# A change to a kernel

A Trainium2 kernel in Tile. Each change is traced through the code before it is run; then its result is given, and at the end why.

## The inputs

From the reference program:

~~~python
D_MODEL = 1024
BATCH = 1
SEQ = 512
DEPTH = 1
GRID_W = 64
D_MIX = D_MODEL
EPS = 1e-6
CONV_W = 256
CONV_K = 3
NA_HEADS = 4
NA_DH = 64
NA_W = NA_HEADS * NA_DH
NA_KH = 8
NA_KW = 16
GDN_HEADS = 4
GDN_DK = 128
GDN_DV = 128
GDN_W = GDN_HEADS * GDN_DV
GDN_CONV_K = 3
GDN_CHUNK = 64
GDN_QKV = 2 * GDN_HEADS * GDN_DK + GDN_W
IN_SPLITS = (CONV_W, CONV_W, CONV_W, NA_W, NA_W, NA_W, GDN_QKV, GDN_W, 2 * GDN_HEADS, 2 * GDN_HEADS)
D_IN = 3 * CONV_W + 3 * NA_W + GDN_QKV + GDN_W + 4 * GDN_HEADS
N_GROUPS = 4
EXPERTS_PER_GROUP = 8
N_EXPERTS = N_GROUPS * EXPERTS_PER_GROUP
TOP_K = 2
D_EXPERT = 512
MOE_BLOCK = 256
CHUNK = 64
HEAD_DIM = 64
N_HEADS_FOX = 8
N_HEADS_CHUNK = 8
WIDTH_FOX = N_HEADS_FOX * HEAD_DIM
WIDTH_CHUNK = N_HEADS_CHUNK * HEAD_DIM
LEFT_CHUNKS = 8
BAND_CHUNKS = LEFT_CHUNKS + 1
REL_CLIP = 128
Q_BLOCK = 128
D_FF = 2816
CONV_WIDTH = 3
LN_EPS = 1e-5
N_MOD = 6
PROJ_COLS = sum(PROJ_SIZES)
_drawn_inputs = setup_inputs
def setup_inputs(seed=0):
    out = dict(first_inputs(seed))
    for name, value in second_inputs(seed + 1).items():
        if name != "x":
            out[name + "_2"] = value
    return out
def setup_inputs(seed=0):
    import zlib
    import numpy as np
    out = dict(_drawn_inputs(seed))
    spreads = {}
    factors = {'norm_mix_w': 4.857,
     'norm_ffn_w': 15.078,
     'na_rpb': 50.373,
     'gdn_a_log': 2.99,
     'gdn_norm_w': 41.841,
     'router_group_b': 64.0,
     'router_expert_b': 64.0,
     'rel_bias_2': 5.837,
     'conv_b_2': 8.0,
     'b_ada_2': 6.537,
     'ln1_b_2': 5.416,
     'ln2_b_2': 5.681}
    for name, (base, spread) in spreads.items():
        noise = np.random.default_rng([zlib.crc32(name.encode()), seed]).standard_normal(out[name].shape)
        drawn = base * np.exp(spread * noise) if base else spread * noise
        out[name] = __import__('jax').numpy.asarray(drawn.astype(out[name].dtype))
    for name, factor in factors.items():
        out[name] = (out[name] * factor).astype(out[name].dtype)
    return out
~~~

## The kernel

This version passes the check below. Parts that the changes do not touch are left out, as marked.

~~~python
import math
from contextlib import ExitStack, contextmanager
import concourse.bass as bass
import concourse.tile as tile
from concourse import bass_utils, mybir
from concourse._compat import with_exitstack
F32 = mybir.dt.float32
F32R = mybir.dt.float32r
BF16 = mybir.dt.bfloat16
I32 = mybir.dt.int32
AF = mybir.ActivationFunctionType
OP = mybir.AluOpType
AX = mybir.AxisListType
P = 128
T = 512
D = 1024
KT = D // P
NTT = T // P
NEG = -1.0e30
CAP = 64
NE = 32
NS, NS2, NS3 = 3, 5, 2
XLAG = 2
NPRE = 4
NOV = 2
NSG = NE - NPRE - NOV
NB = NSG + 2 * NOV
# ... lines 28 to 39 stand in the diff
SHARE = 3
WB = 4
LEAD = 12.0
LA = 4
AE = (0, 0, 1, 1)
QB, PTB, NCB = 10, 4, 4
NR = T // CAP - 1
NW = 3
# ... lines 48 to 76 left out
NROW = _n
_CM = {n: i for i, n in enumerate(("LT", "GT", "LE", "GE", "L16", "L32", "L64"))}
NCM = len(_CM)
class Plan:
    def __init__(self):
        self.st, self.now, self.at = [], 0.0, {}
    def add(self, prio, gen, after=0.0):
        self.st.append([prio, len(self.st), self.now + after, gen, ()])
        self.st.sort(key=lambda s: s[:2])
    def done(self, name, after=0.0):
        self.at[name] = self.now + after
    def run(self):
        while self.st:
            best, soon = None, 1e9
            for s in self.st:
                if any(n not in self.at for n in s[4]):
                    continue
                r = max([s[2]] + [self.at[n] for n in s[4]])
                if r <= self.now:
                    best = s
                    break
                soon = min(soon, r)
            if best is None:
                assert soon < 1e9, [(s[0], s[4]) for s in self.st]
                self.now = soon
                continue
            c = next(best[3], None)
            if c is None:
                self.st.remove(best)
            elif isinstance(c[0], str):
                best[4], best[2] = c, self.now
            else:
                self.now += c[0]
                best[2], best[4] = self.now + c[1], ()
def run_all(*gens):
    for g in gens:
        for _ in g:
            pass
@with_exitstack
def kernel_body(ctx: ExitStack, tc: tile.TileContext, a: dict, out, dbg=None, stop=99):
    nc = tc.nc
    PSUM = bass.MemoryType.PSUM
    def open_pool(name, stack=None, **kw):
        s = ExitStack() if stack is None else stack
        return s, s.enter_context(tc.tile_pool(name=name, bufs=1, reuse_waits="tile", **kw))
    const = ctx.enter_context(tc.tile_pool(name="const", bufs=1))
    stream = ctx.enter_context(tc.tile_pool(name="stream", bufs=NS))
    ps = ctx.enter_context(tc.tile_pool(name="ps", bufs=8, space=PSUM))
    small = ctx.enter_context(tc.tile_pool(name="small", bufs=3))
    dpool = ctx.enter_context(tc.tile_pool(name="rows_dram", bufs=1, space=bass.MemoryType.DRAM))
    uid = [0]
    def nm(s):
        uid[0] += 1
        return f"{s}_{uid[0]}"
# ... lines 131 to 137 stand in the diff
            n *= x
        v = t[:, :n]
        if len(src.shape) == 4:
            v = v.rearrange("p (a b c) -> p a b c", a=src.shape[1], b=src.shape[2])
        elif len(src.shape) == 3:
            v = v.rearrange("p (a b) -> p a b", a=src.shape[1])
        nc.sync.dma_start(v, src)
        return v
    def mm(o, l, r, start, stop):
        nc.tensor.matmul(o, l, r, start=start, stop=stop)
    def stt(o, i0, s, i1, op0, op1, **kw):
        return nc.vector.scalar_tensor_tensor(o, i0, s, i1, op0=op0, op1=op1, **kw)
    def tt(o, i0, i1, op, eng=None):
        (eng or nc.vector).tensor_tensor(o, i0, i1, op)
    def ts_(o, i0, s1, s2, op0, op1=None, eng=None):
        if op1 is None:
            (eng or nc.vector).tensor_scalar(o, i0, s1, None, op0=op0)
        else:
            (eng or nc.vector).tensor_scalar(o, i0, s1, s2, op0=op0, op1=op1)
    def f32v(x):
        return x.bitcast(F32)
# ... lines 159 to 163 left out
    def in_order(chain=True, ENG=ENG):
        traced = nc.cur_bb.bb.instructions
        last = traced[-1]
        yield
        n = next(k for k in reversed(range(len(traced))) if traced[k] is last) + 1
        prev = {}
# ... lines 170 to 185 left out
    rows = const.tile([P, NROW], F32, name="rows")
    ident = const.tile([P, P], F32, name="ident")
    ones = const.tile([P, P], F32, name="ones")
# ... lines 189 to 193 left out
    def col(n, i=None, w=1):
        s, e = _COLS[n]
        return cols[:, s:e] if i is None else cols[:, s + i:s + i + w]
# ... lines 197 to 199 left out
    def bc_rows(colv, n=NTT):
        o = bank()
        for j in range(n):
            nc.tensor.transpose(o[:, j * P:(j + 1) * P], colv[:, j:j + 1].to_broadcast([P, P]), ident)
        return o
    def row_dram(colv, n, pool, scale=1.0):
        tp = bank()
        nc.tensor.transpose(tp[0:n, 0:colv.shape[0]], colv, ident)
        t = pool.tile([n, P], F32, name=nm("rt"))
# ... lines 209 to 212 left out
    class QSum:
        def __init__(self, n):
            self.o, self.i, self.n = bank(), 0, n
# ... lines 216 to 230 left out
    class RunSum:
        def __init__(self, pool, n):
            self.acc = pool.tile([P, T], F32, name=nm("acc"))
            self.prev, self.i, self.n = None, 0, n
# ... lines 235 to 258 left out
        for _ in range(3):
# ... lines 260 to 262 left out
    def split(hi, lo, src, leng=None):
        nc.scalar.copy(hi, src)
        tt(lo, src, f32v(hi), OP.subtract, leng)
    class Act:
        def __init__(self, pool, n, tag, bufs):
            self.hi, self.lo = [], []
            for _ in range(n):
                self.hi.append(pool.tile([P, T], F32R, tag=tag, name=nm(tag), bufs=bufs))
                self.lo.append(pool.tile([P, T], F32R, tag=tag, name=nm(tag), bufs=bufs))
    def wsplit(pool, src, shape, bufs, leng=None):
# ... lines 273 to 282 left out
    def proj_T(wh, wl, act, n, ko=None):
        o = bank()
        ko = ko or range(n)
        for k in ko:
            mm(o, wh[:, k, :], act.hi[k], k == ko[0], False)
            mm(o, wh[:, k, :], act.lo[k], False, False)
            mm(o, wl[:, k, :], act.hi[k], False, k == ko[-1])
        return o
    def proj_N(o, act, wh, wl, k, n):
        for j in range(NTT):
            s = slice(j * P, (j + 1) * P)
            mm(o[j], act.hi[k][:, s], wh, k == 0, False)
            mm(o[j], act.lo[k][:, s], wh, False, False)
            mm(o[j], act.hi[k][:, s], wl, False, k == n - 1)
    def log1p_exp_neg_abs(o, y, pool, tag):
        sh = list(y.shape)
        t1, t2, t3 = [pool.tile(sh, F32, tag=tag + str(n), name=nm("lp"), bufs=1) for n in range(3)]
        stt(t1, y, -1.0, y, OP.mult, OP.max)
        nc.scalar.activation(t1, t1, AF.Exp, scale=-1.0)
        ts_(t2, t1, 2.0, None, OP.add)
        nc.vector.reciprocal(t2, t2)
        tt(t1, t1, t2, OP.mult)
        tt(t2, t1, t1, OP.mult)
        ts_(t3, t2, 1.0 / 17, 1.0 / 15, OP.mult, OP.add)
        for n in (13, 11, 9, 7, 5, 3, 1):
            tt(t3, t3, t2, OP.mult)
# ... lines 309 to 318 stand in the diff
        return wh, wl
    front, adap = open_pool("adap")
    ada_c = {}
    def silu2(o, x, t):
        nc.scalar.activation(t, x, AF.Tanh, scale=0.5)
        stt(o, t, 1.0, x, OP.add, OP.mult)
    def ada_silu(ct, tile_):
# ... lines 326 to 328 left out
    def ada_init(pool, cname):
        ct = pool.tile([P, D], F32, tag="crow", name=nm("crow"))
        nc.sync.dma_start(ct, a[cname].broadcast_to([P, D]))
        ada_c[0] = ct
        return ct
    def ada(pool, wname, mod, b, w=None):
        w = wtile(a[wname][b]) if w is None else w
        for j in range(2):
            sc = pool.tile([P, D], BF16, tag="adascr", name=nm("adascr"))
# ... lines 338 to 359 left out
        def tile(shape, dt, tag=None, name=None, bufs=None):
            return ht(tag or name, dt)
# ... lines 362 to 372 left out
    def begin_front():
# ... lines 374 to 378 left out
        ada_w, wn, nat_w, ws, w0 = {}, {}, {}, {}, {}
# ... lines 380 to 410 left out
        rs = small.tile([P, NTT], F32, tag="rs", name=nm("rs"), bufs=2)
# ... lines 412 to 472 left out
            ada_next.append((wn_, md, b, wtile(a[wn_][b]) if wn_ != "c2" else None))
# ... lines 474 to 476 left out
        for _ in range(n):
# ... lines 478 to 488 left out
    plan = Plan()
# ... lines 490 to 493 left out
    def nat_out():
# ... lines 495 to 503 left out
        for jp in range(2):
            nv = ht("nv").rearrange("p (j f) -> p j f", j=2)
            for i in range(2):
                src = nvd[:, 16 * (2 * jp + i):16 * (2 * jp + i) + 16, :].rearrange("r c f -> c r f")
# ... lines 508 to 534 left out
        nc.scalar.activation(o, src, AF.Copy, scale=taps[1])
# ... lines 536 to 544 left out
    def post_nqk(i, o):
        t = na["qk"[i % 2]][i // 2] = c2("nqk")
        nc.scalar.activation(t.rearrange("p (c r) -> p r c", r=8), o.rearrange("p (r c) -> p r c", r=8), AF.Copy,
                             scale=(1.0 if i % 2 else 0.125))
# ... lines 549 to 555 left out
    def post_kqv2(kind, h, cv):
# ... lines 557 to 571 left out
        sc = 1.0 if kind == 0 else float(P)
# ... lines 573 to 596 left out
    def na_units():
# ... lines 598 to 634 left out
        for h in range(4):
# ... lines 636 to 638 left out
            PT = [ht("PT") for _ in range(4)]
# ... lines 640 to 667 left out
        return bass.AP(tensor=v.tensor, offset=v.offset, ap=[[16 * P + 16, 64], [P, 16], [1, 16]])
# ... lines 669 to 678 left out
    def prep(h):
        C = hs[h]
# ... lines 681 to 742 left out
    def levels(h):
        C = hs[h]
# ... lines 745 to 773 left out
    def scan(h):
        C = hs[h]
        Y = C["Y"]
        yield from need("v%d" % h)
        oN = ht4("oN")
        S = [None, None]
        seen = set()
        for step in range(4):
            W = []
            for d in range(2):
                c = (step, 3 - step)[d]
                b_ = bank()
# ... lines 786 to 813 left out
                    Sn = F1.tile([P, P], F32, tag="S%d" % d, name=nm("S"), bufs=2)
# ... lines 815 to 852 left out
        for g_ in gs:
# ... lines 854 to 872 left out
    def dense():
        nat_out()
        for m, (t, x, y) in enumerate(TILES):
# ... lines 876 to 905 left out
            elif t == "z":
                zs[x] = ht("zs")
                silu2(zs[x], o, zs[x])
                plan.done("z%d" % x, L_R)
            elif t == "g":
                plan.add(PK, kqv(x, y, o))
# ... lines 912 to 915 left out
    def na_all():
        yield from need("m%d" % ORD.rindex("n"))
        yield 0.0, 2.0
        for _ in na_units():
            yield 1.5, L_NA
    with in_order(False, (mybir.EngineType.SP,)):
        for h in range(4):
            plan.add(PH[h], head(h))
        plan.add(PN, na_all())
        plan.add(PD, dense())
        plan.run()
# ... lines 927 to 932 stand in the diff
    stream2 = moe.enter_context(tc.tile_pool(name="stream2", bufs=NS2, reuse_waits="tile"))
    moe, M = open_pool("moe", moe)
    ya, YA = open_pool("ya", side="right")
    yA = Act(YA, KT, "yA", 16)
    for k in KO:
        split(yA.hi[k], yA.lo[k], yf[k] if k < 4 else yg[k - 4])
    class C2:
        @staticmethod
# ... lines 941 to 947 stand in the diff
    G2 = M.tile([P, D], F32, name="G2")
    pat = M.tile([P, 256], F32, name="pat")
    nc.sync.dma_start(pat, a["pat"].broadcast_to([P, 256]))
    m0, M0 = open_pool("moe0")
    wr = M0.tile([P, KT, 64], F32, name="wr")
    nc.sync.dma_start(wr, a["w_r"])
    msk = M0.tile([P, P], F32, name="msk")
    nc.sync.dma_start(msk, a["cmat"][:, 1, :])
    codes = M0.tile([P, NR + 2, NE], F32, name="codes")
    nc.sync.dma_start(codes.rearrange("p r e -> p (r e)"), a["codes"].broadcast_to([P, (NR + 2) * NE]))
    xt = [M.tile([P, 4, T], F32, tag="xs", name=nm("xt"), bufs=2) for _ in range(2)]
# ... lines 959 to 961 left out
    xb = big.rearrange("p a b -> p (a b)").rearrange("p (j f) -> p j f", j=NTT)
# ... lines 963 to 969 left out
    def x1_turn(m):
# ... lines 971 to 973 left out
        for jp in range(2):
            src = tp[:, jp * 256:jp * 256 + 256].rearrange("p (j f) -> p j f", j=2)
# ... lines 976 to 980 left out
    for m in range(KT + XLAG):
# ... lines 982 to 988 left out
        if m == 0:
            with in_order(False):
                sel = M0.tile([P, 36], F32, name="sel")
                tt(sel, ident[:, 0:36], ident[:, 64:100], OP.add)
                stt(ab[:, 8:16], mods[:, 32:40], 1.0, col("nffn"), OP.add, OP.mult)
# ... lines 994 to 999 left out
                nc.sync.dma_start(G2, row_dram(mods[:, 40:48], 8, C2).broadcast_to([P, D]))
# ... lines 1001 to 1004 left out
    rs = small.tile([P, NTT], F32, tag="rs", name=nm("rs"), bufs=2)
    rsqrt(rs, xsum.cols(), 1.0 / D, 1e-6)
    if stop <= 2:
        for m in range(KT - XLAG, KT):
            x1_turn(m)
        dump("x1n", xb)
# ... lines 1011 to 1016 stand in the diff
    nc.scalar.copy(pls, pl)
    pt = bank()
    for j in range(NTT):
        mm(pt[:, j * 36:(j + 1) * 36], pls[:, j * P:(j + 1) * P], sel, True, True)
    lg = M0.tile([P, NTT, 36], F32, name="lg")
    tt(lg, pt[:, :144].rearrange("p (j e) -> p j e", j=NTT), rs[:, :, None].to_broadcast([P, NTT, 36]), OP.mult)
# ... lines 1023 to 1030 left out
    def first_max(vals, w, mx, oh):
        nc.vector.tensor_reduce(mx[:, :, 0], vals, axis=AX.X, op=OP.max)
        t = s3("fm", w)
        idx = s3("ix")
# ... lines 1035 to 1057 left out
    nc.vector.tensor_copy(onb, ones)
# ... lines 1059 to 1066 left out
    tt(key, pr_[:, :128].rearrange("p (j e) -> p j e", j=NTT),
       row("e512")[:, None, :].to_broadcast([P, NTT, 32]), OP.add)
    for i, A in enumerate((A1, A2)):
        t = s3("kt", 32)
        tt(t, key, A, OP.mult)
        nc.vector.tensor_reduce(K[:, i, :], t, axis=AX.X, op=OP.add)
    def group(p0):
# ... lines 1074 to 1152 stand in the diff
        tt(eg4, gl, bcl(gmx, 4), OP.subtract)
        nc.scalar.activation(eg4, eg4, AF.Exp)
        nc.vector.tensor_reduce(pg[:, :, 0], eg4, axis=AX.X, op=OP.add)
        nc.vector.reciprocal(pg, pg)
        gt = M.tile([P, 2, NTT], F32, name="gt")
        ex = s3("ex")
        tt(ex, m2, m1, OP.subtract)
        nc.scalar.activation(ex, ex, AF.Exp)
        dn = s3("dn")
        ts_(dn, ex, 1.0, None, OP.add)
        nc.vector.reciprocal(dn, dn)
        tt(gt[:, 0, :], pg[:, :, 0], dn[:, :, 0], OP.mult)
# ... lines 1165 to 1181 stand in the diff
        yield
        tp = bank()
        for k in range(4):
# ... lines 1185 to 1192 stand in the diff
                k = 2 * kh + i
# ... lines 1194 to 1267 stand in the diff
            nc.vector.tensor_copy(cntf, pr_[:, 128:160])
            ones_r = M0.tile([P, NR * NE], F32, name="ones_r")
            nc.vector.memset(ones_r, 1.0)
            where = M0.tile([P, NR + 2, NE], F32, name="where")
            fl = M0.tile([P, NR, NE], F32, name="fl")
            for r in range(NR):
                ts_(fl[:, r, :], cntf, float(CAP * (r + 1)), None, OP.is_gt)
            two, one, nt, no = [M0.tile([P, NE], F32, name="l%d" % i) for i in range(4)]
            nc.vector.tensor_copy(two, fl[:, 0, :])
            nc.vector.memset(two[:, :NPRE], 0.0)
            nc.vector.tensor_tensor_scan(nt, ones_r[:, :NE], two, 0.0, OP.mult, OP.add)
            stt(two, nt, NOV + 0.5, two, OP.is_lt, OP.mult)
            ts_(one, two, -1.0, 1.0, OP.mult, OP.add)
            nc.vector.memset(one[:, :NPRE], 0.0)
            nc.vector.tensor_tensor_scan(no, ones_r[:, :NE], one, 0.0, OP.mult, OP.add)
            ts_(nt, nt, -2.0, float(NSG + 2 * NOV + 1), OP.mult, OP.add)
            tt(nt, nt, two, OP.mult)
            ex1 = M0.tile([P, NE], F32, name="ex1")
            ts_(ex1, no, -float(NSG + 1), 0.0, OP.add, OP.max)
# ... lines 1287 to 1293 left out
            run = M0.tile([P, NR * NE], F32, name="run")
            nc.vector.tensor_tensor_scan(run, ones_r, flf, 0.0, OP.mult, OP.add)
            stt(where[:, 2:, :].rearrange("p r e -> p (r e)"), run, float(NB), flf, OP.add, OP.mult)
            entc = M0.tile([P, 1], F32, name="entc")
            wf_ = where.rearrange("p r e -> p (r e)")
            stt(wf_, wf_, col("pos1"), codes.rearrange("p r e -> p (r e)"), OP.is_equal, OP.mult, accum_out=entc)
            nc.vector.tensor_copy(olist, bc_rows(entc, 1)[:, :P])
            oef = M0.tile([P, P], F32, name="oef")
            ts_(oef, olist, 1.0 / 512, -0.5 + 1.0 / 1024, OP.mult, OP.add)
            nc.vector.tensor_copy(oint[:, 0, :], oef)
            ts_(oint[:, 1, 0:1], run[:, NR * NE - 1:NR * NE], float(NB), None, OP.add)
            for i in range(2):
                r = slice(CAP * i, CAP * i + CAP)
                ts_(kco[r], olist[r, 0:NB].rearrange("p (n i) -> p i n", i=2)[:, i], col("keycol", 0)[r], -512.0 * i,
                    OP.add, OP.add)
            dump("olist", olist)
            dump("oint", oint[:, 0, :])
    def rows_():
# ... lines 1312 to 1356 stand in the diff
        return t
    def mrow(pool, c, n):
        t = pool.tile([P, D], F32, name=nm(n))
        for i in range(2):
            nc.scalar.copy(t[:, i * 512:(i + 1) * 512], bc_rows(c[:, 4 * i:4 * i + 4]))
        return t
    def sc1(n, bufs=4):
        return small.tile([P, 1], F32, tag=n, name=nm(n), bufs=bufs)
    def sqsum(pool, o, y, bias=0.0):
        nc.scalar.activation(pool.tile([P, D], BF16, tag="junk", name=nm("junk"), bufs=1), y, AF.Square, bias=bias,
                             accum_out=o)
    def turned(act, us, A, B, pool, j0=0, share=9):
        n = len(us) * P
        w_ = slice(j0 * P, j0 * P + n)
        for k in NT8:
            tp = bank()[:, :n]
            for j, u in enumerate(us):
                nc.tensor.transpose(tp[:, j * P:(j + 1) * P], u[:, k * P:(k + 1) * P], ident)
            t = pool.tile([P, n], F32, tag="ntmp", name=nm("ntmp"), bufs=3)
            nc.scalar.activation(act.hi[k][:, w_], tp, AF.Identity, scale=A[:, k:k + 1], bias=B[:, k:k + 1])
            ts_(t, tp, A[:, k:k + 1], B[:, k:k + 1], OP.mult, OP.add)
            tt(act.lo[k][:, w_], t, f32v(act.hi[k][:, w_]), OP.subtract, None if k % share == share - 1 else nc.gpsimd)
            yield
# ... lines 1380 to 1398 stand in the diff
        nmu, v, ir2 = sc1("nmu"), sc1("var"), sc1("ir2")
        ts_(nmu, sums[j], 0.0, -1.0 / D, OP.add, OP.mult)
        sqsum(C2, v, us[j], nmu)
        q_ = rx[:, j:j + 1]
        ts_(q_, q_, 1.0 / D, 1e-6, OP.mult, OP.add)
        ts_(ir2, q_, 1e-5, None, OP.mult)
        sums[j] = nmu, v, ir2
    def root(j):
        nmu, v, ir2 = sums[j]
        ts_(v, v, 1.0 / D, ir2, OP.mult, OP.add)
        nc.scalar.activation(v, v, AF.Sqrt)
    def scaled(j):
        nmu, v, _ = sums[j]
        nc.vector.reciprocal(v, v)
        if j % 2:
            ts_(us[j], us[j], nmu, v, OP.add, OP.mult)
        else:
            tt(nmu, nmu, v, OP.mult)
            nc.scalar.activation(us[j], us[j], AF.Identity, scale=v, bias=nmu)
# ... lines 1418 to 1431 left out
            wh = YA.tile([P, 2, 256], F32R, tag="yA", name=nm("v1"), bufs=16)
            wl = YA.tile([P, 2, 256], F32R, tag="yA", name=nm("v1"), bufs=16)
# ... lines 1434 to 1448 left out
    with in_order():
# ... lines 1450 to 1461 left out
        def get(c):
            if c not in tr_:
                if c in "ABD":
                    tr_[c] = v1_mm({"A": [0], "B": [1], "D": [2, 3]}[c])
                else:
                    j0, j1 = {"a": (0, 1), "b": (1, 2), "d": (2, 4)}[c]
                    tr_[c] = turned(hB, us[j0:j1], mods2[:, 8:16], mods2[:, 0:8], BX, j0)
            return tr_[c]
        for c in SEQ1.split():
            if len(c) == 2:
                {"S": lambda t: scatter(*last2, [t]), "B": begin, "M": moments, "R": root, "C": scaled}[c[0]](int(c[1]))
            elif c == "s":
                next(s_, None)
            elif c == "w":
                for i in W2A:
                    w2ahead[i] = w2_split(i)
            else:
                next(get(c), None)
        assert all(next(g_, 0) == 0 for g_ in tr_.values())
    nc.scalar.activation(rx, rx, AF.Sqrt)
# ... lines 1482 to 1487 stand in the diff
    gates = [None] * 16
    cmg = B2.tile([P, 2, P], F32, name="cmg")
    nc.sync.dma_start(cmg, a["cmat"][:, 3:5, :])
    ba, BA = open_pool("BA")
    dmask = BA.tile([P, P], F32, name="dmask")
    ts_(dmask, cmg[:, 1], 1.0, -NEG, OP.subtract, OP.mult)
    qkv = {br: {"q": [None] * 4, "k": [None] * 4} for br in range(2)}
    def proj_v(br):
        vN = qkv[br]["v"] = [B2.tile([P, 512], F32, tag="gate", name=nm("vN"), bufs=NG) if br else
                             BA.tile([P, 512], F32, name=nm("vN")) for _ in range(NTT)]
        if br == 1:
            for hf in range(2):
                for j in range(NTT):
                    nc.scalar.copy(vN[j][:, 256 * hf:256 * hf + 256], v1p[hf][j // 2][:, (j % 2) * 256:(j % 2) * 256 + 256])
            return
        for hf in range(2):
            wv = wtile(a["w_v2"][br, hf])
# ... lines 1505 to 1518 left out
    def proj_qk(br, j):
# ... lines 1520 to 1529 left out
        kh, kl = [t("kh") for _ in range(2)], t("kl")
# ... lines 1531 to 1575 left out
    def attention():
        pend = []
        def finish(x):
            br, hp, hh, i, sp, den, PT, po = x
            w_ = (i + 1) * P
# ... lines 1581 to 1603 left out
        for br in (1, 0):
            q = qkv[br]
            for hp in range(4):
                nb, PT = [], []
                for hh in range(2):
                    h = 2 * hp + hh
                    n_ = BA.tile([P, T], F32, tag="ncb", name=nm("ncb"), bufs=NCB)
                    if br == 0:
                        r_ = q["cum"].rearrange("o (j h p) -> o h j p", j=NTT, p=P)[:, h]
# ... lines 1613 to 1616 left out
                    PT.append(BA.tile([P, 1280], F32, tag="PT", name=nm("PT"), bufs=PTB))
                po = None
                for i in range(NTT):
                    for hh in range(2):
                        h, pr, w_ = 2 * hp + hh, slice(64 * hh, 64 * hh + 64), (i + 1) * P
# ... lines 1622 to 1650 left out
        for i, _ in enumerate(main):
# ... lines 1652 to 1698 left out
    w2s, W2 = open_pool("W2")
# ... lines 1700 to 1710 left out
        t = pool.tile([P, 512], F32, tag="gt", name=nm("gt"), bufs=2)
# ... lines 1712 to 1720 left out
    us, st1, st2 = [None] * NTT, [None] * NTT, [None] * NTT
# ... lines 1722 to 1729 left out
    def ln1_step(j):
        if j < NTT:
            st1[j] = spread(W2, xb[:, j], [s1[:, j, i:i + 1] for i in range(2)])
        if j:
            sm = sc1("sm")
            stt(xb[:, j - 1], us[j - 1], st1[j - 1][1], lnb, OP.mult, OP.add, accum_out=sm)
            st2[j - 1] = spread(W2, xb[:, j - 1], [sm])
        if j < NTT:
            us[j] = W2.tile([P, D], F32, tag="un", name=nm("un"), bufs=4)
# ... lines 1739 to 1769 left out
    for n in range(2):
        o = [bank() for _ in range(NTT)]
        ws = []
# ... lines 1773 to 1831 left out
    for half in range(2):
# ... lines 1833 to 1854 left out
        for n in range(2):
            tail = half == 1 and n == 1
            o = [bank() for _ in range(NTT)]
            ws = []
# ... lines 1859 to 1900 left out
def layout(i):
# ... lines 1902 to 1907 left out
    def slab(t, n=2):
        m = t.shape[0]
        return t.reshape(m // n, n, *t.shape[1:]).transpose(0, 2, 1, 3, 4)
    def fcol(v):
        return v.reshape(-1, P).T
    r = {}
    r["xT"] = A("x")[0].T.reshape(KT, P, T).transpose(1, 0, 2)
    keyc = (np.arange(P) // 64 * 512 + np.arange(P) % 64)[:, None]
    cv = {"c": fcol(A("c")[0]), "c2": fcol(A("c_2")[0]), "nmix": fcol(A("norm_mix_w")[0]),
# ... lines 1917 to 1919 left out
          "cb2": fcol(A("conv_b_2")[0]), "keycol": np.concatenate([keyc, keyc + 1024], axis=1).astype(f),
          "pos1": (np.arange(P) + 1.0).astype(f)[:, None]}
    r["cols"] = np.concatenate([cv[n] for n in _COLS], axis=1)
    rv = {"dtb": A("gdn_dt_bias")[0].reshape(-1), "alog": A("gdn_a_log")[0].reshape(-1),
          "rbias": np.concatenate([A("router_group_b")[0], A("router_expert_b")[0]]), "bf": A("b_f_2")[0],
          "iota": np.arange(32).astype(f),
          "e512": (512 * np.arange(32)).astype(f)}
# ... lines 1927 to 1932 stand in the diff
    r["cmat"] = np.stack(mats, axis=1).astype(f)
    r["eye"] = np.broadcast_to(np.eye(16, dtype=f), (64, 16, 16))
    for n, w, c in (("wada", "w_ada", "c"), ("wada2", "w_ada_2", "c_2")):
        t = A(w)[0].T.reshape(48, P, D)
        if n == "wada":
            t = t[[i for k in range(8) for i in (k, 8 + k)] + list(range(16, 48))]
        r[n] = t.reshape(24, 2, P, D).transpose(0, 2, 1, 3)
# ... lines 1940 to 1944 left out
    st = {"n": lambda i, _: (NQ, NK)[i % 2] + 128 * (i // 2), "g": lambda k, h: (GK, GQ, GV)[k] + 128 * h,
          "c": lambda j, w_: (CC, CX, CB)[w_] + 128 * j, "z": lambda h, _: GZ + 128 * h}
    starts = [st[t](x, y) for t, x, y in TILES]
    r["w_inT"] = slab(ftile(np.concatenate([w[:, s:s + P] for s in starts], axis=1)))
    r["w_outT"] = slab(ftile(A("w_out")[0]))
    rpb = A("na_rpb")[0]
    cidx = np.arange(64)
# ... lines 1952 to 2004 left out
~~~

## The check

Each version is built for the chip and then run in the instruction-level simulator with its race detector on. The run must end, and the outputs must be finite and agree with the reference within bounds. A version can fail by a data race, a semaphore race, a deadlock, NaN or inf, wrong values, a read of memory that it has not written, or a refusal by the build. The simulator fills memory that was never written with NaN and refuses most reads of bytes that still belong to an earlier tile. Tile gives a tile its slot at its first write; tiles of one tag take their slots in the order in which the code first writes them, while other ready work may be reordered; a deadlock over slots is found when the kernel is built. The race detector takes semaphore waits and drains, with what follows from them, as order. Queue order serves between TensorE's matmuls and transposes, except in the row-tile case below; on another engine it does not order a compute instruction's write after an earlier compute instruction's read, whatever the distance. It also counts as data races, when nothing orders them, two engines on one PSUM bank and 32-partition quadrant, reads included; two matmuls from different row tiles of one tiling mode into one bank and quadrant; and two Pool instructions in which different Q7 cores both read or both write the same 16 partitions, the cores being counted from each operand's start partition. A wait on an engine's compute instruction covers its earlier compute instructions. Most reads of SBUF or PSUM bytes last written under another tensor's name are refused, padding included.

## Change 1, to the kernel above

~~~diff
--- before.py
+++ after.py
@@ -28,12 +28,14 @@
 seq_g = [0, 4, NSG - 2, 8, NSG + 2, 12, 16, 20]
 NLOOP = 6
 LASTP = 22
-WSEQ = "sssttttt" + "xx"
-U_AT = (11, 12)
-PLAN0 = [(0, 2), (0, 4), (0, 0), (0, 0)]
-PLAN3 = [(0, 1), (0, 1), (4, 2), (4, 2)]
-PLAN2 = [[(0, 1), (0, 0), (2, 1), (2, 1)], [(0, 0), (0, 0), (2, 1), (2, 1)]]
-PLAN1 = [(0, 1), (0, 2), (4, 3), (4, 3)]
+NE4 = 4
+NLATE = 11
+WSEQ = "tttttkxssseeee"
+U_AT = (15, 16)
+PLAN_F = {0: [(0, 0, 0, 0), (0, 1, 1, 0), (1, 1, 1, 1), (1, 1, 1, 1)],
+          4: [(1, 0, 1, 0), (0, 0, 0, 0), (1, 1, 1, 1), (1, 1, 1, 1)],
+          3: [(1, 0, 1, 0), (1, 1, 1, 1), (1, 1, 1, 1)],
+          1: [(1, 1, 0, 4)]}
 SEQ1 = ("S0 B0 S1 M0 B1 R0 S2 M1 C0 B2 R1 S3 M2 C1 B3 R2 " + "a " * 9 + "M3 C2 R3 C3 s s s s " + "A b " * 9 + "B d " * 9 +
         "w " + "D " * 9)
 W2A = (8, 9, 10)
@@ -131,7 +133,7 @@
     def bank():
         return ps.tile([P, 512], F32, tag="b", name=nm("b"))
     def wtile(src, pool=None, tag="ws"):
-        kw = {"bufs": 2} if tag == "xs" else {"bufs": 1} if tag == "kg" else {}
+        kw = {"xs": {"bufs": 2}, "kg": {"bufs": 1}, "we": {"bufs": NE4}}.get(tag, {})
         t = (pool or stream).tile([P, 2048], F32, tag=tag, name=nm(tag), **kw)
         n = 1
         for x in src.shape[1:]:
@@ -309,10 +311,11 @@
             ts_(t3, t3, 1.0 / n, None, OP.add)
         stt(o, t1, 2.0, t3, OP.mult, OP.mult)
     cmn, CN = open_pool("common", side="right")
+    c4p = [*open_pool("c4", side="right")]
     def c2(name, shape=(P, T), dt=F32):
         return CN.tile(list(shape), dt, tag="t2", name=nm(name), bufs=8)
     def c4(name, shape, dt=F32R):
-        return CN.tile(list(shape), dt, tag="w4", name=nm(name), bufs=2 * NW)
+        return c4p[1].tile(list(shape), dt, tag="w4", name=nm(name), bufs=2 * NW)
     def csplit(src, shape, leng=None):
         wh, wl = c4("wh", shape), c4("wl", shape)
         split(wh, wl, src, leng)
@@ -927,6 +930,7 @@
     f2.close()
     front.close()
     if stop <= 1:
+        c4p[0].close()
         cmn.close()
         return
     moe = ExitStack()
@@ -941,7 +945,17 @@
         def tile(shape, dt, tag=None, name=None, bufs=None):
             return c2(tag or name, shape, dt)
     K = M.tile([P, 2, NTT], F32, name="K")
-    kg = {}
+    ud = dpool.tile([T, D], F32, name="ud")
+    yd = dpool.tile([2 * T, D], F32, name="yd")
+    rt = M.tile([P, NTT, 2, 2], F32R, name="rt")
+    rtg = M.tile([P, NTT, 2, 4], F32R, name="rtg")
+    tokr = M.tile([P, T], F32, name="tokr")
+    nc.sync.dma_start(tokr, a["tokr"].broadcast_to([P, T]))
+    for j in range(NTT):
+        for r_ in (rt, rtg):
+            for i in range(2):
+                ts_(r_[:, j, i, 0:1], col("pos1"), float(P * j), None, OP.add)
+                ts_(r_[:, j, i, 1:2], col("pos1"), 0.0, float(T * i), OP.mult, OP.add)
     olist = M.tile([P, P], F32, name="olist")
     oint = M.tile([P, 2, P], I32, name="oint")
     kco = M.tile([P, NB // 2], F32, name="kco")
@@ -1011,6 +1025,7 @@
         m0.close()
         moe.close()
         ya.close()
+        c4p[0].close()
         cmn.close()
         return
     pls = c2("pls")
@@ -1074,79 +1089,103 @@
         sl = M.tile([P, 256], F32, tag="slots", name=nm("slots"), bufs=1)
         tt(sl.rearrange("p (b s) -> p b s", b=4), olist[:, p0:p0 + 4][:, :, None].to_broadcast([P, 4, CAP]),
            pat[:, None, 0:CAP].to_broadcast([P, 4, CAP]), OP.add)
-        return make_xs(sl)
-    hN = [[[YA.tile([P, 512], F32R, tag="yA", name=nm("hN"), bufs=16) for _ in range(2)] for _ in range(NTT)]
-          for _ in range(2)]
-    for i in range(2):
-        for j in range(NTT):
-            v = xb[:, j, i * 512:(i + 1) * 512]
-            hi, lo = hN[0][j][i], hN[1][j][i]
+        return make_xs(sl, 1 if p0 == NSG + 2 else 2, rtg if p0 == seq_g[-1] else rt)
+    ya.close()
+    c4p[0].close()
+    ex_, EX = open_pool("ex", side="right")
+    xg = [EX.tile([P, D], F32, name="xg%d" % h) for h in range(2)]
+    for h in range(2):
+        nc.gpsimd.memset(xg[h], 0.0)
+    y_first = [EX.tile([P, D], F32, tag="y", name=nm("y"), bufs=2)]
+    for j in range(NTT):
+        for i in range(2):
+            f_ = slice(i * 512, (i + 1) * 512)
             u = c2("xr")
-            nc.scalar.activation(u, v, AF.Copy, scale=rs[:, j:j + 1])
-            split(hi, lo, u, nc.gpsimd)
+            nc.scalar.activation(u, xb[:, j, f_], AF.Copy, scale=rs[:, j:j + 1])
+            nc.scalar.dma_start(ud[j * P:(j + 1) * P, f_], u)
     def evac_x(o, b, m):
         A, B = ab[:, 8 + m:9 + m], mods[:, 24 + m:25 + m]
         if m % 2:
             nc.scalar.activation(o, b, AF.Identity, scale=A, bias=B)
         else:
             ts_(o, b, A, B, OP.mult, OP.add)
-    def make_xs(slots):
+    def make_xs(slots, nh=2, r_=None, np_=P):
         xs = M.tile([P, KT, 256], F32, tag="xs", name=nm("xs"), bufs=2)
-        return xs, fill_xs(slots, xs)
+        ix = {}
+        return xs, fill_xs(slots, xs, nh, r_ or rt, np_, ix), ix
     last = [None]
-    def fill_xs(slots, xs):
-        oh = c4("oh", [P, NTT, 256])
+    def fill_xs(slots, xs, nh, r_, np_, ix):
+        w = nh * P
+        oh = [EX.tile([P, NTT, 256], F32R, tag="oh", name=nm("oh"), bufs=2) for _ in range(2)]
         for j in range(NTT):
-            t = M.tile([P, 256], F32, tag="oht", name=nm("oht"), bufs=2)
-            ts_(t, slots, K[:, 1, j:j + 1], None, OP.is_equal)
-            last[0] = stt(oh[:, j], slots, K[:, 0, j:j + 1], t, OP.is_equal, OP.add)
+            for i in range(2):
+                ts_(oh[i][:, j, :w], slots[:, :w], K[:, i, j:j + 1], None, OP.is_equal)
+        yield
+        n = r_.shape[3]
+        b = bank()[:, :2 * n].rearrange("p (h n) -> p h n", h=2)
+        for h in range(nh):
+            for j in range(NTT):
+                for i in range(2):
+                    mm(b[:, h], oh[i][:, j, h * P:(h + 1) * P], r_[:, j, i], j == 0 and i == 0, j == NTT - 1 and i == 1)
+        sc = small.tile([P, 2, n], F32, tag="sc", name=nm("sc"), bufs=2)
+        e = small.tile([P, 2], F32, tag="se", name=nm("se"), bufs=2)
+        gi = small.tile([P, 2], I32, tag="gi", name=nm("gi"), bufs=2)
+        ri = M.tile([P, 2], I32, tag="ri", name=nm("ri"), bufs=3)
+        nc.vector.tensor_copy(sc[:, :nh], b[:, :nh])
+        ts_(e[:, :nh], sc[:, :nh, 0], 0.0, 4096.0, OP.is_equal, OP.mult)
+        stt(gi[:, :nh], sc[:, :nh, 0], -1.0, e[:, :nh], OP.add, OP.add)
+        tt(e[:, :nh], e[:, :nh], sc[:, :nh, 1], OP.add)
+        last[0] = stt(ri[:, :nh], sc[:, :nh, 0], -1.0, e[:, :nh], OP.add, OP.add)
+        ix["ri"], ix["sc"] = ri, sc
+        for h in range(nh):
+            nc.gpsimd.indirect_dma_start(out=xg[h][:np_], out_offset=None, in_=ud[:, :],
+                                         in_offset=bass.IndirectOffsetOnAxis(ap=gi[:np_, h:h + 1], axis=0),
+                                         bounds_check=T - 1, oob_is_err=False)
         yield
         for m in NT8:
             b = bank()[:, :256]
-            for j in range(NTT):
-                for q in range(2):
-                    mm(b, hN[q][j][m // 4][:, (m % 4) * P:(m % 4 + 1) * P], oh[:, j], j == 0 and q == 0,
-                       j == NTT - 1 and q == 1)
-            evac_x(xs[:, m], b, m)
+            w = (nh - 1) * P + np_
+            for h in range(nh):
+                nc.tensor.transpose(b[:, h * P:h * P + np_], xg[h][:np_, m * P:(m + 1) * P], ident[:np_, :np_])
+            evac_x(xs[:, m, :w], b[:, :w], m)
             yield
-    def key_rows():
-        t = M.tile([P, 4, T], F32, tag="kg", name=nm("kg"), bufs=1)
-        kg["K"], kg["G"] = t[:, 0:2], t[:, 2:4]
-        for i in range(2):
-            nc.scalar.copy(kg["K"][:, i, :], bc_rows(K[:, i, :]))
+    def send(Y, ri, h, np_=P):
+        nc.gpsimd.indirect_dma_start(out=yd[:, :], out_offset=bass.IndirectOffsetOnAxis(ap=ri[:np_, h:h + 1], axis=0),
+                                     in_=Y[:np_], in_offset=None, bounds_check=2 * T - 1, oob_is_err=False)
     seq, nis = list(WSEQ), [0]
     ahead, st3 = [], [None]
     def issue(src, skip=""):
         nis[0] += 1
         if nis[0] in U_AT:
             seq.insert(0, "u")
+        skip += "e" if nis[0] > 6 * NE - NLATE else ""
         i = next(i for i, c in enumerate(seq) if c not in skip)
         c = seq.pop(i)
         if c != "x":
             seq.append(c)
-        pool, tag = {"s": (stream, "ws"), "t": (stream2, "ws2"), "u": (st3[0], "ws3"), "x": (M, "xs")}[c]
+        pool, tag = {"s": (stream, "ws"), "t": (stream2, "ws2"), "u": (st3[0], "ws3"), "x": (M, "xs"), "k": (M, "kg"),
+                     "e": (EX, "we")}[c]
         return wtile(src, pool, tag)
     def wexp(src):
         return ahead.pop(0) if ahead else issue(src)
-    class Halves:
-        def __init__(self, n, shape):
-            self.h = shape[1] // 2
-            self.t = [c4(n, [P, self.h, *shape[2:]], F32) for _ in range(2)]
-        def __getitem__(self, ix):
-            return self.t[ix[1] // self.h][(ix[0], ix[1] % self.h) + ix[2:]]
-    def pre_issue():
-        ts = [[a[n][e, q] for n, q in (("ew1", 0), ("ew3", 0), ("ew1", 1), ("ew3", 1), ("ew2", 0), ("ew2", 1))] for e in range(2)]
-        ts = ts[0] + ts[1]
-        got = {0: wtile(ts[0], M, "kg")}
-        for i in (1, 2, 4, 5, 6, 7, 8, 9, 10, 11):
-            got[i] = issue(ts[i])
-        got[3] = Halves("wx", [P, 4, 512])
-        for i in range(2):
-            nc.sync.dma_start(got[3].t[i], ts[3][:, 2 * i:2 * i + 2])
-        ahead.extend(got[i] for i in range(12))
-    xs = Halves("xf", [P, KT, 256])
-    pre_issue()
-    fill0 = fill_xs(pat, xs)
+    def wreq(unit, q):
+        w = unit["w"]
+        if callable(w):
+            w = unit["w"] = w()
+        return [w[0][q], w[1][q]] if q < 2 else list(w[2])
+    def order_w(us_):
+        for i, u in enumerate(us_):
+            for q in range(2):
+                yield from wreq(u, q)
+            if i:
+                yield from wreq(us_[i - 1], 2)
+        yield from wreq(us_[-1], 2)
+    def static(e):
+        return lambda: [[a[n][e, q] for q in range(2)] for n in ("ew1", "ew3", "ew2")]
+    wq = order_w([{"w": static(e)} for e in range(NPRE)])
+    for _ in WSEQ:
+        ahead.append(issue(next(wq)))
+    xs, fill0, ix = make_xs(pat)
     for _ in range(3):
         next(fill0)
     with tc.issue_after(last[0].ins):
@@ -1165,17 +1204,18 @@
         tt(gt[:, 1, :], gt[:, 0, :], ex[:, :, 0], OP.mult)
         dump("K", K)
         dump("gt", gt)
-    def expert(xs, sl, w1s, w3s, w2s, wexp=wexp, side=lambda i: None):
+    def expert(xs, sl, u, wexp=wexp):
         n = sl.stop - sl.start
         r = [slice(0, n), slice(P - n, P)]
         b = [bank(), bank()]
         for kh in range(2):
-            w1, w3 = wexp(w1s[kh]), wexp(w3s[kh])
-            side(kh)
+            w1, w3 = [wexp(x) for x in wreq(u, kh)]
             for i in range(4):
                 k = 4 * kh + i
                 mm(b[0][r[0], :], xs[:, k, sl], w1[:, i, :], k == 0, k == KT - 1)
                 mm(b[1][r[1], :], xs[:, k, sl], w3[:, i, :], k == 0, k == KT - 1)
+            if kh == 0:
+                yield
         s_, g_ = c2("sil", (n, 512)), c2("ge", (n, 512))
         nc.scalar.activation(s_, b[0][r[0], :], AF.Silu)
         tt(g_, s_, b[1][r[1], :], OP.mult)
@@ -1185,8 +1225,9 @@
             nc.tensor.transpose(tp[:, k * n:(k + 1) * n], g_[:, k * P:(k + 1) * P], ident[0:n, 0:n])
         gT = c2("gT", (P, 4 * n)).rearrange("p (k s) -> p k s", k=4)
         nc.scalar.copy(gT.rearrange("p k s -> p (k s)"), tp[:, :4 * n])
-        side(3)
+        yield
         b = [bank(), bank()]
+        w2s = wreq(u, 2)
         for kh in range(2):
             w2 = wexp(w2s[kh])
             for i in range(2):
@@ -1194,74 +1235,74 @@
                 for q in range(2):
                     mm(b[q][r[q], :], gT[:, k, :], w2[:, i, q * 512:(q + 1) * 512], k == 0, k == 3)
         yield [b[q][r[q], :] for q in range(2)]
-    def slot_side(kc, np_):
-        S, t = c2("S", dt=F32R), c2("St")
-        gs = small.tile([P, 2], F32, tag="gs", name=nm("gs"), bufs=2)
-        for i in range(2):
-            stt(t[:np_], kg["K"][:np_, i, :], kc, kg["G"][:np_, i, :], OP.is_equal, OP.mult, accum_out=gs[:np_, i:i + 1])
-        ts_(t[:np_], kg["K"][:np_, 1, :], kc, None, OP.is_equal)
-        stt(S[:np_], kg["K"][:np_, 0, :], kc, t[:np_], OP.is_equal, OP.add)
+    def slot_side(sc):
+        S = c2("S", dt=F32R)
+        ts_(S, tokr, sc[:, 0:1], None, OP.is_equal)
         gsl = small.tile([P, 1], F32, tag="gsl", name=nm("gsl"))
-        tt(gsl[:np_], gs[:np_, 0:1], gs[:np_, 1:2], OP.add)
+        tt(gsl, sc[:, 2:3], sc[:, 3:4], OP.add)
         return S, gsl
-    def out_tiles():
-        return c4("Yh", [P, D]), c4("Yl", [P, D])
-    def evac_y(b, Yh, Yl, gsl, r, leng=nc.gpsimd):
+    def out_tile():
+        return y_first.pop() if y_first else EX.tile([P, D], F32, tag="y", name=nm("y"), bufs=2)
+    def evac(b, Y, r):
+        for q in range(2):
+            f_ = slice(q * 512, (q + 1) * 512)
+            tt(Y[r, f_], b[q], G2[r, f_], OP.mult)
+    def evac_y(b, Yh, Yl, gsl, r):
         for q in range(2):
             y, f_ = c2("y")[r], slice(q * 512, (q + 1) * 512)
             stt(y, b[q], gsl[r], G2[r, f_], OP.mult, OP.mult)
-            split(Yh[r, f_], Yl[r, f_], y, leng)
-    def scatter(*x):
-        run_all(scatter_steps(*x))
-    def scatter_steps(Yh, Yl, S, np_, js=range(NTT)):
+            split(Yh[r, f_], Yl[r, f_], y)
+    def scatter(Yh, Yl, S, js):
         for j in js:
             for q in range(2):
                 f_ = slice(q * 512, (q + 1) * 512)
                 b = bank()
-                mm(b, S[:np_, j * P:(j + 1) * P], Yh[:np_, f_], True, False)
-                mm(b, S[:np_, j * P:(j + 1) * P], Yl[:np_, f_], False, True)
+                mm(b, S[:, j * P:(j + 1) * P], Yh[:, f_], True, False)
+                mm(b, S[:, j * P:(j + 1) * P], Yl[:, f_], False, True)
                 tt(xb[:, j, f_], xb[:, j, f_], b, OP.add)
-                yield
     def dyn(i):
         ev = nc.values_load(oint[0:1, 0, i:i + 1] if isinstance(i, int) else oint[0:1, 0, bass.ds(i, 1)], min_val=0,
                             max_val=NE - 1, engines=(mybir.EngineType.SP,))
         return [[a[n][bass.ds(ev, 1), q].rearrange("o p a b -> (o p) a b") for q in range(2)]
                 for n in ("ew1", "ew3", "ew2")]
     late = []
-    def run_pair(xs, sl, kc, units, fill=iter(()), mid=None, leng=nc.gpsimd, plan=None):
-        n = P // len(units)
-        back = scatter_steps(*late.pop()) if late else iter(())
-        def take(g_, k):
-            for _ in range(k):
-                next(g_, None)
-        def side(i, q):
-            b_, f_ = (plan or PLAN1 if len(units) == 1 else plan or PLAN2[i])[q]
-            take(back, b_)
-            take(fill, f_)
-        for i, u in enumerate(units):
-            r = slice(n * i, n * i + n)
-            x = expert(xs, slice(sl + r.start, sl + r.stop), *u(), side=lambda q, i=i: side(i, q))
+    def results(u, b):
+        ps_, r = u["pair"], u["rows"]
+        if u["last"]:
+            if "Y" not in ps_:
+                ps_["S"], ps_["Y"] = slot_side(made[ps_["grp"]][2]["sc"][:, ps_["h"]]), \
+                    [EX.tile([P, D], F32R, tag="oh", name=nm("Yp"), bufs=2) for _ in range(2)]
+            evac_y(b, *ps_["Y"], ps_["S"][1], r)
+            if r.stop == P:
+                late.append((*ps_["Y"], ps_["S"][0]))
+            return
+        if "Y" not in ps_:
+            ps_["Y"] = out_tile()
+        evac(b, ps_["Y"], r)
+        if r.stop == P:
+            send(ps_["Y"], made[ps_["grp"]][2]["ri"], ps_["h"])
+    def run(us_):
+        prev = None
+        def end(p):
+            next(p[1])
+            results(p[0], next(p[1]))
+        for u in us_:
+            h = u.get("hook", lambda i: None)
+            h(0)
+            x = expert(u["xs"](), u["sl"], u)
             next(x)
-            if leng is None and i == 1:
-                tc.keep_in_program_order(nc.scalar.activation(small.tile([P, 1], F32, tag="warm", name=nm("warm")),
-                                                              ones[:, 0:1], AF.Sqrt))
-            if i == 0:
-                if mid is not None:
-                    mid()
-                S, gsl = slot_side(kc, P)
-            side(i, 2)
-            b = next(x)
-            if i == 0:
-                Yh, Yl = out_tiles()
-            evac_y(b, Yh, Yl, gsl, r, leng)
-        run_all(back)
-        late.append((Yh, Yl, S, P))
-    def static(e):
-        return lambda: [[a[n][e, q] for q in range(2)] for n in ("ew1", "ew3", "ew2")]
-    listed = {}
-    def pair(xs, i, p, fill=iter(())):
-        units = [lambda q=q: listed.get(q) or dyn(q) for q in ((p, p + 1) if p < NSG else (p,))]
-        run_pair(xs, 2 * CAP * i, kco[:, p // 2:p // 2 + 1], units, fill, leng=None if p == LASTP else nc.gpsimd)
+            h(1)
+            if prev:
+                next(prev[1])
+            h(2)
+            next(x)
+            h(3)
+            if prev:
+                results(prev[0], next(prev[1]))
+                if "after" in prev[0]:
+                    prev[0]["after"]()
+            prev = u, x
+        end(prev)
     def listing():
         with tc.issue_after(last[0].ins):
             cntf = M0.tile([P, NE], F32, name="cntf")
@@ -1312,45 +1353,86 @@
         listing()
         m0.close()
         st3[0] = moe.enter_context(tc.tile_pool(name="stream3", bufs=NS3, reuse_waits="tile"))
-        key_rows()
         for i in range(2):
-            nc.scalar.copy(kg["G"][:, i, :], bc_rows(gt[:, i, :]))
-    def beyond(p):
-        scatter(*late.pop())
-        for e in range(2):
-            w1s, w3s, w2s = listed[p + e] = dyn(p + e)
-            for src in (w1s[0], w3s[0], w1s[1], w3s[1], *w2s)[:NS + NS2 - 6 * e]:
-                ahead.append(issue(src, "u"))
+            g_ = small.tile([P, NTT], F32, tag="gr", name=nm("gr"))
+            nc.scalar.copy(rtg[:, :, i, 2], gt[:, i, :])
+            tt(g_, gt[:, i, :], f32v(rtg[:, :, i, 2]), OP.subtract)
+            nc.vector.tensor_copy(rtg[:, :, i, 3], g_)
+    def beyond(nxt_us):
+        for src, _ in zip(order_w(nxt_us), range(len(WSEQ) - 1)):
+            ahead.append(issue(src, "u"))
         if a.get("_over", True):
             nov = nc.values_load(oint[0:1, 1, 0:1], min_val=NB, max_val=NB + 2 * T // CAP - 1)
             with tc.For_i(NB, nov, 1) as it:
-                w_ = dyn(it)
+                u = {"w": dyn(it)}
                 kb = small.tile([P, 1], F32, tag="gsl", name=nm("kb"))
                 nc.vector.tensor_copy(kb, olist[:, bass.ds(it, 1)])
                 sl = M.tile([P, 256], F32, tag="slots", name=nm("sl"), bufs=1)
                 ts_(sl, pat, kb, None, OP.add)
-                kc = small.tile([P, 1], F32, tag="gsl", name=nm("kc"))
-                tt(kc, col("keycol", 0), kb, OP.add)
-                xo, fill = make_xs(sl)
+                xo, fill, ix = make_xs(sl, 1, None, CAP)
                 run_all(fill)
-                S, gsl = slot_side(kc[0:CAP], CAP)
-                Yh, Yl = out_tiles()
-                x = expert(xo, slice(0, CAP), *w_, lambda src: wtile(src, st3[0], "ws3"))
-                next(x)
-                evac_y(next(x), Yh, Yl, gsl, slice(0, CAP))
-                scatter(Yh, Yl, S, CAP)
-    run_pair(xs, 0, col("keycol", 0), [static(e) for e in (0, 1)], fill0, rows_, plan=PLAN0)
-    nxt, fill = group(0)
-    run_pair(xs, 2 * CAP, col("keycol", 1), [static(e) for e in (2, 3)], fill, plan=PLAN3)
-    run_all(fill)
-    for n, p0 in enumerate(seq_g):
-        xs = nxt
-        if n == NLOOP:
-            beyond(p0)
-        nxt, fill = group(seq_g[n + 1]) if n + 1 < len(seq_g) else (None, iter(()))
-        for i in range(1 if p0 == NSG + 2 else 2):
-            pair(xs, i, p0 + 2 * i, fill)
-        run_all(fill)
+                x = expert(xo, slice(0, CAP), u, lambda src: wtile(src, st3[0], "ws3"))
+                for _ in range(3):
+                    next(x)
+                Y = out_tile()
+                evac(next(x), Y, slice(0, CAP))
+                send(Y, ix["ri"], 0, CAP)
+    groups = [[{"w": static(e), "n": CAP} for e in range(NPRE)]]
+    for p0 in seq_g:
+        g_ = []
+        for p in range(p0, min(p0 + 4, NB)):
+            if p < NSG:
+                g_.append({"w": lambda p=p: dyn(p), "n": CAP})
+            elif (p - NSG) % 2 == 0:
+                g_.append({"w": lambda p=p: dyn(p), "n": P})
+        groups.append(g_)
+    made = {0: (xs, fill0, ix)}
+    def hook(g_, i):
+        def steps(q):
+            if g_ == 0 and i == 0:
+                if q == 2:
+                    run_all(made[0][1])
+                if q == 3:
+                    rows_()
+                return
+            if i == 0 and q == 1:
+                run_all(made[g_][1])
+            k = g_ + 1
+            n = PLAN_F[len(groups[g_]) if g_ else 0][i][q]
+            if k < len(groups) and n:
+                if k not in made:
+                    made[k] = group(seq_g[k - 1])
+                for _ in range(n):
+                    next(made[k][1], None)
+        return steps
+    for n, g_ in enumerate(groups):
+        at = 0
+        pairs = [{"grp": n, "h": h} for h in range(2)]
+        for i, u in enumerate(g_):
+            u["xs"] = lambda n=n: made[n][0]
+            u["sl"] = slice(at, at + u["n"])
+            u["rows"] = slice(at % P, at % P + u["n"])
+            u["pair"] = pairs[at // P]
+            u["last"] = n == len(groups) - 1 and at >= P
+            u["hook"] = hook(n, i)
+            at += u["n"]
+    def zero_rows():
+        z = out_tile()
+        nc.gpsimd.memset(z, 0.0)
+        send(z, made[len(groups) - 1][2]["ri"], 1)
+    def come_back():
+        for j in range(NTT):
+            t = EX.tile([P, 2048], F32, tag="we", name=nm("yb"), bufs=NE4).rearrange("p (i f) -> p i f", i=2)
+            nc.gpsimd.dma_start(t, yd.rearrange("(i j p) f -> j p i f", i=2, j=NTT)[j])
+            for i in range(2):
+                stt(xb[:, j], t[:, i], gt[:, i, j:j + 1], xb[:, j], OP.mult, OP.add)
+    flat_us = [u for g_ in groups for u in g_]
+    n0 = sum(len(g_) for g_ in groups[:1 + NLOOP])
+    run(flat_us[:n0])
+    beyond(flat_us[n0:])
+    flat_us[-5]["after"] = zero_rows
+    flat_us[-3]["after"] = come_back
+    run(flat_us[n0:])
     def drow(pool, n):
         t = pool.tile([P, D], F32, name=nm(n))
         nc.sync.dma_start(t, a[n].broadcast_to([P, D]))
@@ -1380,19 +1462,22 @@
     ts_(mods2[:, 8:16], mods2[:, 8:16], 1.0, None, OP.add)
     ALPHA = 2.0 ** 0.25
     if stop <= 4:
-        scatter(*late.pop())
+        scatter(*late.pop(), range(NTT))
         dump("x2n", xb)
         moe.close()
-        ya.close()
+        ex_.close()
         cmn.close()
         return
     last2 = late.pop()
+    ex_.close()
+    c4p[:] = open_pool("xc", side="right")
+    ya, YA = open_pool("yb", side="right")
     frow = stream.tile([P, 2048], F32, tag="ws", name=nm("frow"))[:, :D]
     nc.sync.dma_start(frow, a["fnrow"].broadcast_to([P, D]))
     rx = small.tile([P, NTT], F32, tag="rx", name="rx", bufs=1)
     us, sums = [None] * NTT, [None] * NTT
     def begin(j):
-        us[j], sums[j] = c4("xc", [P, D], F32), sc1("sm")
+        us[j], sums[j] = c4p[1].tile([P, D], F32, name=nm("xc")), sc1("sm")
         stt(us[j], xb[:, j], 1.0, frow, OP.mult, OP.mult, accum_out=sums[j])
         sqsum(C2, rx[:, j:j + 1], xb[:, j])
     def moments(j):
@@ -1482,6 +1567,7 @@
     nc.vector.reciprocal(rx, rx)
     bx.close()
     ya.close()
+    c4p[0].close()
     cmn.close()
     nc.sync.dma_start(x2d, xb)
     oF = big
@@ -1927,6 +2013,7 @@
     r["pat"] = (np.arange(256) // 64 * 512 + np.arange(256) % 64).astype(f)[None]
     r["codes"] = (512 * np.arange(NE)[None] + CAP * np.array([0, 1] + list(range(1, NR + 1)))[:, None]).astype(f).reshape(1, -1)
     r["rows"] = np.concatenate([rv[n] for n in _ROWS])[None]
+    r["tokr"] = np.arange(1, T + 1).astype(f)[None]
     pi, ji = np.arange(P)[:, None], np.arange(P)[None, :]
     x_ = pi ^ ji
     mats = [pi == ji, pi < ji, pi > ji, pi <= ji, pi >= ji] + [(x_ >= s) & (x_ < 2 * s) & (pi > ji) for s in (16, 32, 64)]
~~~

### Trace

1. The diff, hunk by hunk.
 - Constants: `NE4 = 4`, `NLATE = 11`, `WSEQ` of 14 letters, `PLAN_F` in place of `PLAN0` to `PLAN3`.
 - `wtile`: tag `"we"` with 4 buffers.
 - `c4` moves to its own pool `c4p`, with early-exit closes.
 - After `K`: DRAM tiles `ud` [512, 1024] and `yd` [1024, 1024]; SBUF `rt`, `rtg`, `tokr`.
 - `hN` goes; pool `ex` holds `xg` (2), `y` (2), `oh` (2), `we` (4). `fill_xs` becomes one-hot, index matmul, indirect gather, transposes.
 - `expert` gains yields; `side` goes.
 - `send`, `out_tile`, `evac`, `results` and `run` replace `run_pair`.
 - `rows_` fills `rtg` gates; `beyond` uses gather and send; `hook`, `zero_rows` and `come_back` drive the schedule.
 - `xc` and `yb` pools follow; input `tokr` is added.

2. Space on the right side. Freed: `yA`, 16 x 2048 = 32768 bytes, and `w4`, 6 x 4096 = 24576, together 57344. Added in `ex`: `xg` 2 x 4096, `y` 2 x 4096, `oh` 2 x 4096, `we` 4 x 8192 = 57344. The two are equal. In `M`, `tokr` adds 2048 and the two `oht` buffers of 1024 go; `rt` and `rtg` add 64 + 128. No growth worth a sum.

3. Index values. `rt[...,0] = pos1 + 128 j`, at most 512, and `rt[...,1] = 512 i`. A slot hit gives `sc0 = token + 1`, an empty slot 0. For a hit, `gi = token` and `ri = token + 512 i`. For an empty slot, `e = 4096`, so `gi = ri = 4095`, beyond `bounds_check=T - 1` and `2 * T - 1`; the row is skipped with `oob_is_err=False`. Does a skipped `xg` row hold unwritten bytes? `nc.gpsimd.memset(xg[h], 0.0)` comes first, so it holds zeros or an older row, finite. Closed.

4. PSUM of the index matmuls. For `h = 0` the group of 8 matmuls ends before `h = 1` issues its start in the same bank. The Trainium skill's PSUM page says that such a start clears bits, not data, so the finished columns stand. Closed.

5. Is every row of `yd` written before `come_back`? `seq_g = [0,4,24,8,28,12,16,20]`. Group sizes with the static one are 4, 4, 4, 3, 4, 1, 4, 4, 4, in all 32. `n0` = 24, so the second run takes groups 7 and 8. `flat_us[-5]` is the last unit of group 7; its `after` runs in the trip of group 8's first unit, after `h(1)` has run `run_all(made[8][1])`, so `ri` exists. It sends zeros for half 1. `flat_us[-3]` completes half 0, sends it, then `come_back` reads. Half 1 goes through `late`. The rows are covered.

6. Weight order. `order_w` gives u0 q0, u0 q1, u1 q0, u1 q1, u0 w2. `run` does u0 kh 0, u0 kh 1, u1 kh 0, u0 transposes, u1 kh 1, u0 w2. Each `next` takes tiles in that order, so the `ahead` list matches its consumers.

7. The yields of `expert` are: (a) after kh 0, (b) after `g_`, (c) after `gT`, (d) the results. In `run`: `h(0)`, `next(x)` to (a), `h(1)`, `next(prev)` to (c), `h(2)`, `next(x)` to (b), `h(3)`, then results. Hence the matmuls of k = 0..3, which read `xs[:, 0..3, sl]`, are traced before `h(1)`.

8. The yields of `fill_xs` are: one after the `oh` writes, one after the gathers, then one per m. A full fill takes 10 `next` calls. `PLAN_F[4]` sums to 2 + 0 + 4 + 4 = 10, and `PLAN_F[3]` to 2 + 4 + 4 = 10. `PLAN_F[1]` gives 1 + 1 + 0 + 4 = 6, i.e. one-hot, gather and m = 0..3; the next group's kh 0 reads exactly k = 0..3, and `run_all(made[g_][1])` at q == 1 fills m = 4..7 before kh 1. Middle trips close.

9. First trip, group 0. Who writes `xs[:, 1]`, `xs[:, 2]` and `xs[:, 3]` before kh 0 of unit 0? The generator is advanced by
 `for _ in range(3): next(fill0)`.
 Call 1 writes `oh` and stops. Call 2 issues the index matmuls and gathers and stops. Call 3 does m = 0 through `evac_x(xs[:, m, :w], b[:, :w], m)` and stops. Only m = 0 has been traced. The old generator had one yield before the m loop, so the same three calls gave m = 0 and 1, and `PLAN0[0] = (0, 2)` gave m = 2 and 3 through `side(kh)` before the kh 0 matmuls.

10. Does any hook cover the gap? For group 0, unit 0:
 `if g_ == 0 and i == 0: if q == 2: run_all(made[0][1])`, then return.
 `h(0)` and `h(1)` do nothing. `run_all` comes at `h(2)`, after `next(x)` has traced
 `mm(b[0][r[0], :], xs[:, k, sl], w1[:, i, :], ...)` for k = 0, 1, 2, 3 with `sl = slice(0, 64)`. The code between the `range(3)` loop and `def expert` is printed without a gap (router gates only) and does not touch `fill0`. `made = {0: (xs, fill0, ix)}` does not advance it, and `beyond` comes much later. The gap stands.

11. What do those reads see? Tile builds its order from the trace: a later write to `xs[:, 1..3]` waits for the earlier matmul reads, not the reverse. So there is no cycle, and the matmul reads bytes not yet written by this tile. The `"xs"` tag in `M` has two slots, first taken by the two `xt` tiles of [P, 4, T], 8192 bytes each, then by the `x` weight tile of `WSEQ` and by this `xs`, which is also 8192 bytes. The slot therefore still carries an `xt` tile's bytes at m = 1..3. The check refuses most reads of bytes last written under another tensor's name. This holds on every schedule, since the dependency order forces the evacuations of m = 1..3 after the reads.

12. Remaining places, briefly. In the overflow loop `np_ = 64` limits gather, transposes and send to 64 rows, and `xs[:, m, :64]` is what `slice(0, CAP)` reads. At `beyond`, group 7's fill has had its 10 calls from group 6, so sharing `xg[0]` does not spoil it. The gates of `rtg` are written in `rows_`, at `h(3)` of the first unit, before group 8 is made. The whole-128 units (p = 26, 28) need both blocks to be of one expert; the lines deciding `where[:, 1]` are left out.

13. Weighing. Slot counts, indices, weight order and `yd` coverage close. The one certain fault is in the first expert: three calls on `fill0` reach only m = 0, while kh 0 reads k = 0..3. It does not depend on routing or timing, and it is met before any value reaches an output. The forecast is a refused read of bytes still belonging to an earlier tile.

Verdict before the run: it reads memory that it has not written, or goes out of bounds (chance of passing: 4 in 100).

### Result

The version read memory that it had not written, or went out of bounds.

~~~text
RuntimeError: Attempt to read data for sbuf tensor xs_949_4050 (id: 737) accessed memory that's potentially conflicting with
  - xt_846_3549 (line 972, id: 659)
~~~

## Trying a fix

Steps 9 to 11 found it: `xs_949_4050` (id 737) is the first expert's tile, and `xt_846_3549` (id 659, line 972) the earlier owner of its slot. Before kh 0, `fill0` needs two preparation calls plus four for m = 0 to 3: six, as `PLAN_F[1]` already supplies.

~~~diff
--- before.py
+++ after.py
@@ -1187,5 +1187,5 @@
         ahead.append(issue(next(wq)))
     xs, fill0, ix = make_xs(pat)
-    for _ in range(3):
+    for _ in range(6):
         next(fill0)
     with tc.issue_after(last[0].ins):
~~~

Six calls write m = 0 to 3 before kh 0 reads them; `run_all` at q == 2 writes m = 4 to 7 before kh 1. No tile is added, and the extra PSUM banks are short-lived. The main risk is a hidden second fault: `last2` is read by `scatter` after `ex_.close()`, while `xc` and `yb` reuse that space. Their sizes suggest that `xc` covers only `xg` and `y`, so passing is more likely than not. Chance of passing: 72 in 100.

The patched version passed the check.

The patched version passed in the simulator and was not run on a chip. The patch cures the fault: m = 0 to 3 are traced before the first expert reads them. It traces m = 1 to 3 ahead of the router gates. By the code the three calls could also have gone into `hook` at q == 0; that was not run. The forecast's placement of `xc` guesses at the layout; the run found no fault there.

## Why change 1 failed

The deciding rule is the check's: most reads of bytes that still belong to an earlier tile are refused, and the first expert's matmul reads of `xs` are such reads. That the later evacuations wait for these reads, and cannot come first, follows from Tile's dependency order.

Two edits make the gap together: the new yield after the gathers costs the three calls m = 1, and with `PLAN0[0] = (0, 2)` gone nothing traces m = 2 and 3 before kh 0.

By the code a chip would be harmed too: the matmuls would multiply stale values (not run).

The trace in hindsight. The trace's forecast was right. Steps 9 and 10 decided it, and step 11 predicted the kind of message. Step 2 leaves out `ri` in `M`, three buffers of 8 bytes, and the new tiles in `small`; the build found room for them. The pass of the patched version settles the doubts on `yd` coverage, weight order and index values for the checked inputs, under the simulator only. Step 12 left the `where[:, 1]` question to lines left out, and the verdict did not rest on it. The trace did not weigh the reads of `last2` after `ex_.close()`; the check passed with them in place.

To carry over. When a change adds, moves or drops a yield in a generator that other code advances by fixed counts, or changes one of those counts, recount every such caller, the hand-written prologue included. For the first trip, list which slices have been traced as written before the first instruction that reads them.
